# A change to a kernel

A Trainium2 kernel in raw Bass. Each change is traced through the code before it is run; then its result is given, and at the end why.

## The inputs

From the reference program:

~~~python
D_MODEL = 1024
BATCH = 1
SEQ = 256
DEPTH = 2
CHUNK = 64
N_A_LAYERS = DEPTH // 2
N_B_LAYERS = DEPTH - N_A_LAYERS
N_DENSE_LAYERS = (DEPTH + 1) // 2
N_MOE_LAYERS = DEPTH // 2
A_HEADS = 8
A_HEAD_DIM = D_MODEL // A_HEADS
A_WIDTH = A_HEADS * A_HEAD_DIM
A_CONV = 4
A_IN_COLS = 4 * A_WIDTH + 2 * A_HEADS
B_Q_HEADS = 16
B_KV_HEADS = 4
B_HEAD_DIM = 64
B_GROUP = B_Q_HEADS // B_KV_HEADS
WINDOW = 128
WINDOW_CHUNKS = WINDOW // CHUNK
BAND = (WINDOW_CHUNKS + 1) * CHUNK
REL_BUCKETS = 32
REL_MAX_DIST = 128
D_FF = 2816
N_EXPERTS = 8
TOP_K = 2
D_FF_EXPERT = 3584
MOE_BLOCK = 256
EPS = 1e-6
kernel_name = "hybrid_yoco_deltanet_swa_sink_moe"
_drawn_inputs = setup_inputs
def setup_inputs(seed: int = 0) -> dict:
    key = jax.random.key(seed)
    ks = iter(jax.random.split(key, 32))
    f32 = jnp.float32
    def nrm(shape, scale):
        return jax.random.normal(next(ks), shape, f32) * scale
    def gain(shape):
        return 1.0 + nrm(shape, 0.02)
    dt = jnp.exp(jax.random.uniform(next(ks), (N_A_LAYERS, A_HEADS), f32,
                                    math.log(1e-3), math.log(1e-1)))
    return {
        "x": nrm((BATCH, SEQ, D_MODEL), 1.0),
        "attn_norm_w": gain((DEPTH, D_MODEL)),
        "ffn_norm_w": gain((DEPTH, D_MODEL)),
        "a_w_in": nrm((N_A_LAYERS, D_MODEL, A_IN_COLS), D_MODEL ** -0.5),
        "a_conv_w": nrm((N_A_LAYERS, A_CONV, 3 * A_WIDTH), A_CONV ** -0.5),
        "a_a_log": jnp.log(jax.random.uniform(next(ks), (N_A_LAYERS, A_HEADS), f32, 1.0, 16.0)),
        "a_dt_bias": dt + jnp.log(-jnp.expm1(-dt)),
        "a_onorm_w": gain((N_A_LAYERS, A_HEAD_DIM)),
        "a_w_out": nrm((N_A_LAYERS, A_WIDTH, D_MODEL), A_WIDTH ** -0.5),
        "kv_norm_w": gain((D_MODEL,)),
        "w_kv": nrm((D_MODEL, 2 * B_KV_HEADS * B_HEAD_DIM), D_MODEL ** -0.5),
        "b_w_q": nrm((N_B_LAYERS, D_MODEL, B_Q_HEADS * B_HEAD_DIM), D_MODEL ** -0.5),
        "b_sinks": nrm((N_B_LAYERS, B_Q_HEADS), 0.5),
        "b_w_o": nrm((N_B_LAYERS, B_Q_HEADS * B_HEAD_DIM, D_MODEL), (B_Q_HEADS * B_HEAD_DIM) ** -0.5),
        "rel_bias": nrm((REL_BUCKETS, B_Q_HEADS), 0.5),
        "ffn_w_gate": nrm((N_DENSE_LAYERS, D_MODEL, D_FF), D_MODEL ** -0.5),
        "ffn_w_up": nrm((N_DENSE_LAYERS, D_MODEL, D_FF), D_MODEL ** -0.5),
        "ffn_w_down": nrm((N_DENSE_LAYERS, D_FF, D_MODEL), D_FF ** -0.5),
        "moe_router": nrm((N_MOE_LAYERS, D_MODEL, N_EXPERTS), D_MODEL ** -0.5),
        "moe_w_gate": nrm((N_MOE_LAYERS, N_EXPERTS, D_MODEL, D_FF_EXPERT), D_MODEL ** -0.5),
        "moe_w_up": nrm((N_MOE_LAYERS, N_EXPERTS, D_MODEL, D_FF_EXPERT), D_MODEL ** -0.5),
        "moe_w_down": nrm((N_MOE_LAYERS, N_EXPERTS, D_FF_EXPERT, D_MODEL), D_FF_EXPERT ** -0.5),
        "final_norm_w": gain((D_MODEL,)),
    }
def setup_inputs(seed=0):
    import zlib
    import numpy as np
    out = dict(_drawn_inputs(seed))
    spreads = {}
    factors = {'kv_norm_w': 4.477, 'b_sinks': 40.213, 'final_norm_w': 7.971}
    for name, (base, spread) in spreads.items():
        noise = np.random.default_rng([zlib.crc32(name.encode()), seed]).standard_normal(out[name].shape)
        drawn = base * np.exp(spread * noise) if base else spread * noise
        out[name] = __import__('jax').numpy.asarray(drawn.astype(out[name].dtype))
    for name, factor in factors.items():
        out[name] = (out[name] * factor).astype(out[name].dtype)
    return out
~~~

## The kernel

This version passes the check below. Parts that the changes do not touch are left out, as marked.

~~~python
import math
from contextlib import ExitStack
import numpy as np
import concourse.bass as bass
from concourse import mybir
F32 = mybir.dt.float32
F32R = mybir.dt.float32r
I32 = mybir.dt.int32
U32 = mybir.dt.uint32
ALU = mybir.AluOpType
ACT = mybir.ActivationFunctionType
AX = mybir.AxisListType
P = 128
T, D = 256, 1024
NT, KT = T // P, D // P
# ... lines 16 to 18 left out
JP = H // 2
# ... lines 20 to 26 left out
FF, FS = 2816, 256
E, TOPK = 8, 2
FE, ES = 3584, 512
NF, NE = FF // FS, FE // ES
# ... lines 31 to 96 left out
def trunk(nc, ins, consts, cat, out):
    ctx = ExitStack()
    with ctx:
# ... lines 100 to 110 left out
        xt = nc.alloc_sbuf_tensor_at("xt", [P, KT, T], F32, offset=xt0)
# ... lines 112 to 120 left out
        top_idx = sb("top_idx", [P, NT, 8], U32)
        slot_row = [sb(f"slot_row{k}", [P, 1], U32) for k in range(2)]
        ws0 = -(-nc.sbuf_base // 64) * 64
        ws = nc.alloc_sbuf_tensor_at("ws", [P, 28672], F32, offset=ws0)
        def rounded(name, words, at):
            return nc.alloc_sbuf_tensor_at(name, [P, words], F32R, offset=at)
        whi = [rounded(f"weights_hi{k}", 4096, ws0 + 4 * o_) for k, o_ in enumerate((20480, 16384, 8192))]
        wlo = [rounded(f"weights_lo{k}", 4096, ws0 + 4 * o_) for k, o_ in enumerate((24576, 12288, 4096))]
        first_chunk = nc.alloc_sbuf_tensor_at("first_chunk", [P, KT * ES], F32, offset=ws0 + 4 * 24576)
        qhi = [rounded(f"qkv_hi{k}", 4096, ws0 + 4 * o_) for k, o_ in enumerate((11776, 16896))]
        qlo = [rounded(f"qkv_lo{k}", 4096, slot0 + 4 * k * KT * 512) for k in range(3)]
        x0h = rounded("qkv_x_hi", KT * T, ws0 + 4 * 24064)
        x0l = rounded("qkv_x_lo", KT * T, xn0)
        last_hi = rounded("last_down_hi", 2048, ws0 + 4 * 18432)
        last_lo = rounded("last_down_lo", 2048, ws0 + 4 * 10240)
        last_hTh = rounded("last_hidden_hi", 512, ws0 + 4 * 14336)
        last_hTl = rounded("last_hidden_lo", 512, ws0 + 4 * 22528)
        hTh = rounded("hidden_hi", 512, ws0 + 4 * 1024)
        hTl = rounded("hidden_lo", 512, ws0 + 4 * 1536)
        end_hTh = rounded("end_hidden_hi", 512, xn0 + 4 * D)
# ... lines 141 to 146 stand in the diff
        xn_rows = nc.dram_tensor("xn_rows", (T + P, D), F32, kind="Internal").ap()
        h_rows = nc.dram_tensor("h_rows", (T + P, D), F32, kind="Internal").ap()
        bias_rows = nc.dram_tensor("bias_rows", (QH, RELS + 1), F32, kind="Internal")
        def K(name):
            o, n = cat[name]
            return cst[:, o:o + n]
        def view(t, off, *dims):
            n = 1
            for d in dims:
                n *= d
            v = t[:, off:off + n]
            if len(dims) == 2:
                return v.rearrange("p (a b) -> p a b", b=dims[1])
            if len(dims) == 3:
                return v.rearrange("p (a b c) -> p a b c", b=dims[1], c=dims[2])
            return v
        def rstd_of(k):
            return k if k < 3 else k - 1
        def many(ap, n):
            return ap.unsqueeze(1).to_broadcast([ap.shape[0], n, ap.shape[1]])
        def wide(ap, n):
            return ap.unsqueeze(2).to_broadcast([ap.shape[0], ap.shape[1], n])
        g8 = [view(s, 0, KT, 512) for s in slot]
# ... lines 170 to 193 left out
        S = view(ws, 27136, H, DH)
# ... lines 195 to 204 left out
        vS = view(ws, 5120, NT, T)
# ... lines 206 to 219 left out
        wcol = [view(sm, 372, KT), view(sm, 380, KT), view(ws, 28296, KT)]
# ... lines 221 to 266 left out
        loaded = [sem(f"loaded{k}") for k in range(3)]
        s_ss, s_rstd, s_xn, s_tp = sem("s_ss"), sem("s_rstd"), sem("s_xn"), sem("s_tp")
        s_xta, s_xtv = sem("s_xta"), sem("s_xtv")
        s_xth, s_xtl = sem("s_xth"), sem("s_xtl")
        q_hi, q_lo, q_lop, s_x0h, s_x0l = (sem(n) for n in ("q_hi", "q_lo", "q_lop", "s_x0h", "s_x0l"))
# ... lines 272 to 291 left out
        s_oss, s_orstd, s_fold = sem("s_oss"), sem("s_orstd"), sem("s_fold")
        s_wo_mm = sem("s_wo_mm")
        f_g, f_u, f_t, f_d = sem("f_g"), sem("f_u"), sem("f_t"), sem("f_d")
        f_act, f_hid, f_hT, f_hTl = sem("f_act"), sem("f_hid"), sem("f_hT"), sem("f_hTl")
        s_kmm, s_kT, s_vmm2, s_vS, s_qmm, s_qT = (sem(n) for n in ("s_kmm", "s_kT", "s_vmm2", "s_vS", "s_qmm", "s_qT"))
# ... lines 297 to 312 left out
        s_first, s_first_f = sem("s_first"), sem("s_first_f")
        PRE = [3, 3, 3]
        PRE_A = [n + NF for n in PRE]
        PRE_M = [PRE_A[0] + 1, PRE_A[1] + 2, PRE_A[2] + 1]
        w_in, conv_w = ins["a_w_in"], ins["a_conv_w"]
        NATIVE = {0: 0, 2: 1, 4: 2}
        first_gate = view(slot[1], KT * FS, KT, FS)
        class Mlp:
            def __init__(self, g, u, t, d, act, hid, hT, hTl, first, cols):
                self.g, self.u, self.t, self.d, self.act, self.hid, self.hT, self.hTl = g, u, t, d, act, hid, hT, hTl
                self.first, self.cols = first, cols
        ffn = Mlp(f_g, f_u, f_t, f_d, f_act, f_hid, f_hT, f_hTl, 0, KT * FS)
        moe = Mlp(m_g, m_u, m_t, m_d, m_act, m_hid, m_hT, m_hTl, NF, KT * ES)
# ... lines 326 to 331 left out
        def cols(w, c0, n):
            return w[:, c0:c0 + n].rearrange("(k p) n -> p k n", p=P)
        @block.sync
        def _(sp):
            sp.dma_start(h[:, :, :], ins["x"][0].rearrange("(t p) d -> p t d", p=P)).then_inc(s_x, 16)
            def load(k, dst, src, free=None, count=0):
                if free is not None:
                    sp.wait_ge(free, count)
                sp.dma_start(dst, src).then_inc(loaded[k], 16)
            sp.wait_ge(s_const, 16)
            for c in range(10):
                w, c0 = (w_in[0], 512 * COLS[c]) if c < 8 else (ins["a_w_out"][0], 512 * (c - 8))
                if c == 0:
                    sp.dma_start(g8[0][:, 0:4, :], cols(w[0:D // 2], c0, 512)).then_inc(s_w0, 16)
                    load(0, g8[0][:, 4:8, :], cols(w[D // 2:D], c0, 512))
                elif c < 3:
                    load(c, g8[c], cols(w, c0, 512))
                elif c < 9:
                    load(c % 3, g8[c % 3], cols(w, c0, 512), s_proj, 4 * (c - 3) + 4)
                else:
                    load(c % 3, g8[c % 3], cols(w, c0, 512), s_gate_mm, 2)
            wg, wu, wd = ins["ffn_w_gate"][0], ins["ffn_w_up"][0], ins["ffn_w_down"][0]
            gf = [view(s, 0, KT, FS) for s in slot]
            df = view(slot[2], 0, 2, D)
            def ffn_gu(k, w, s, free, count):
                load(k, gf[k], w[:, bass.ds(s * FS, FS)].rearrange("(k p) n -> p k n", p=P), free, count)
            def ffn_d(s, free, count):
                load(2, df, wd[bass.ds(s * FS, FS), :].rearrange("(k p) n -> p k n", p=P), free, count)
            ffn_gu(1, wu, 0, s_wmm, 2)
            sp.dma_start(first_gate, cols(wg, 0, FS)).then_inc(s_first_f, 16)
            ffn_gu(1, wu, 1, w_lo[1], 2)
            ffn_d(0, s_wo_mm, 3)
            ffn_gu(0, wg, 1, s_wo_mm, 4)
            with sp.Fori(2, NF) as s:
                ffn_gu(0, wg, s, w_lo[0], 2 * s)
                ffn_gu(1, wu, s, w_lo[1], 2 * s)
                ffn_d(s - 1, w_lo[2], 2 * s - 2)
            ffn_d(NF - 1, w_lo[2], 2 * NF - 2)
            load(0, g8[0], cols(ins["w_kv"], 0, 512), w_lo[0], 2 * NF)
            load(1, g8[1], cols(ins["b_w_q"][0], 0, 512), w_lo[1], 2 * NF)
            load(2, g8[2], cols(ins["b_w_q"][0], 512, 512), w_lo[2], 2 * NF)
            mg, mu, md = ins["moe_w_gate"][0], ins["moe_w_up"][0], ins["moe_w_down"][0]
            sp.wait_ge(f_g, NF)
            sp.dma_start(view(first_chunk, 0, KT, ES), cols(mg[0], 0, ES)).then_inc(s_first, 16)
            load(0, g8[0], cols(ins["b_w_o"][0], 0, 512), s_vmm2, 2)
            load(1, g8[1], cols(ins["b_w_o"][0], 512, 512), s_qmm, 2)
            load(2, d4[2], md[0][0:ES, :].rearrange("(k p) n -> p k n", p=P), s_qmm, 4)
            load(0, g8[0], cols(mg[0], ES, ES), s_aw, 3)
            load(1, g8[1], cols(mu[0], 0, ES), s_aw, 4)
            for t in range(NT):
                sp.wait_ge(s_h, 8 + 2 * t + 2)
                sp.dma_start(h_rows[t * P:(t + 1) * P, :], h[:, t, :]).then_inc(s_rows, 16)
            sp.dma_start(h_rows[T:T + P, :], h[:, 0, :]).then_inc(s_rows, 16)
            for t in range(NT):
                sp.wait_ge(s_xn, 4 * 3 + 2 * t + 2)
                sp.dma_start(xn_rows[t * P:(t + 1) * P, :], xn[:, t, :]).then_inc(s_rows, 16)
            sp.dma_start(xn_rows[T:T + P, :], xn[:, 0, :]).then_inc(s_rows, 16)
            load(1, g8[1], cols(mu[0], ES, ES), w_lo[1], 2 * NF + 2)
            sp.wait_ge(s_items, 1)
            n_more = sp.value_load(n_item[0:1, 0:1], min_val=E - 1, max_val=ITEMS - 1)
            def e_load(i, e, e1, last):
                def gu(k, w, x, f, s):
                    load(k, g8[k], w[bass.ds(x, 1), :, bass.ds(f * ES, ES)].rearrange("e (k p) n -> p (e k) n", p=P),
                         w_lo[k], s * 2 + 2 * NF)
                def dn(f, s):
                    load(2, d4[2],
                         md[bass.ds(e, 1), bass.ds(f * ES, ES), :].rearrange("e (k p) n -> p (e k) n", p=P),
                         w_lo[2], s * 2 + 2 * NF)
                with sp.Fori(2, NE) as f:
                    gu(0, mg, e, f, i * NE + f)
                    gu(1, mu, e, f, i * NE + f)
                    dn(f - 1, i * NE + (f - 1))
                if not last:
                    gu(0, mg, e1, 0, i * NE + NE)
                    gu(1, mu, e1, 0, i * NE + NE)
                if last:
                    load(0, d4[0],
                         md[bass.ds(e, 1), (NE - 1) * ES:FE, :].rearrange("e (k p) n -> p (e k) n", p=P),
                         w_lo[0], i * (2 * NE) + (2 * NE + 2 * NF))
                else:
                    dn(NE - 1, i * NE + (NE - 1))
                if not last:
                    gu(0, mg, e1, 1, i * NE + (NE + 1))
                    gu(1, mu, e1, 1, i * NE + (NE + 1))
                    load(2, d4[2],
                         md[bass.ds(e1, 1), 0:ES, :].rearrange("e (k p) n -> p (e k) n", p=P),
                         w_lo[2], i * (2 * NE) + (2 * NE + 2 * NF))
            with sp.Fori(0, n_more) as i:
                e = sp.value_load(e_item[0:1, bass.ds(i, 1)], min_val=0, max_val=E - 1)
                e1 = sp.value_load(e_item[0:1, bass.ds(i + 1, 1)], min_val=0, max_val=E - 1)
                e_load(i, e, e1, False)
            e = sp.value_load(e_item[0:1, bass.ds(n_more, 1)], min_val=0, max_val=E - 1)
            e_load(n_more, e, e, True)
            for t in range(NT):
                for q in range(2):
                    sp.wait_ge(s_xn, 4 * 4 + 2 * t + q + 1)
                    sp.dma_start(out[0, t * P:(t + 1) * P, q * 512:(q + 1) * 512],
                                 xn[:, t, q * 512:(q + 1) * 512]).then_inc(s_out, 16)
            sp.wait_ge(s_out, 16 * 2 * NT)
        @block.gpsimd
        def _(pool):
# ... lines 433 to 454 left out
            for c in range(6):
                pool.wait_ge(q_hi, 2 * c + 2 if c else 1)
                w_ = slice(2048, 4096) if c else slice(0, 2048)
                pool.tensor_tensor(qlo[c % 3][:, w_], slot[c % 3][:, w_], qhi[(c + 1) % 2][:, w_].bitcast(F32),
                                   ALU.subtract).then_inc(q_lop, 1)
# ... lines 460 to 502 left out
        def _(act):
# ... lines 504 to 510 left out
            def square(k, t, q, h_done=None, count=0):
                if h_done is not None:
                    act.wait_ge(h_done, count)
                act.activation(sq_junk[:, 2 * t + q, :], h[:, t, q * 512:(q + 1) * 512], ACT.Square, scale=D ** -0.5,
# ... lines 515 to 519 left out
            def turned(k, groups=range(4)):
                if k not in NATIVE:
                    for g in groups:
                        t, q = divmod(g, 2)
                        act.wait_ge(s_tp, 4 * rstd_of(k) + g + 1)
                        act.activation(view(xth, 0, KT, T)[:, 4 * q:4 * q + 4, t * P:(t + 1) * P],
                                       bank[6 + q][:, :].rearrange("p (a b) -> p a b", b=P),
                                       ACT.Copy).then_inc(s_xth, 1)
                    return
                for g in (g for g in groups if g % 2 == 0):
                    act.wait_ge(s_tp, 4 * rstd_of(k) + g + 1)
                    act.activation(xt[:, 0:4, (g // 2) * P:(g // 2 + 1) * P],
                                   bank[6][:, :].rearrange("p (a b) -> p a b", b=P), ACT.Copy).then_inc(s_xta, 1)
            def q_round(c, j):
                if j == 0 or c == 0:
                    act.wait_ge(loaded[c % 3], 16 * (c // 3 + 1))
# ... lines 536 to 538 left out
                act.activation(qhi[(c + 1) % 2][:, w_], slot[c % 3][:, w_], ACT.Copy).then_inc(q_hi, 1)
# ... lines 540 to 550 left out
            act.activation(qhi[1][:, 0:2048], slot[0][:, 0:2048], ACT.Copy).then_inc(q_hi, 1)
            turned(0, (2, 3))
            for t in range(NT):
                act.wait_ge(s_xta, t + 1)
                act.wait_ge(s_xtv, t + 1)
                act.activation(view(x0h, 0, KT, T)[:, :, t * P:(t + 1) * P], xt[:, :, t * P:(t + 1) * P],
                               ACT.Copy).then_inc(s_x0h, 1)
# ... lines 558 to 562 left out
            def first_tap(n):
# ... lines 564 to 573 left out
                act.activation(conv[:, n % 2, :], bank[n % 4][:, 0:T], ACT.Copy,
                               scale=cw[:, 72 + ct:73 + ct]).then_inc(s_tap, 1)
# ... lines 576 to 582 left out
            act.activation(beta, tail[:, :, 0:JP], ACT.Exp, scale=-1.0).then_inc(s_bexp, 1)
# ... lines 584 to 614 left out
            for lv in range(1, LEVELS):
                for g in range(2):
                    n = 2 * lv + g
                    act.wait_ge(s_X, n + 1)
                    act.activation(xs[:, g * 8:(g + 1) * 8, :], bank[g][:, :].rearrange("p (a b) -> p a b", b=C),
                                   ACT.Copy).then_inc(s_xs, 1)
            for g in range(2):
                act.wait_ge(s_wmm, g + 1)
                for par in range(2):
                    act.activation(wT[:, 8 * g:8 * g + 8, par, :], bank[2 + par][:, :].rearrange("p (a b) -> p a b", b=C),
                                   ACT.Copy).then_inc(s_w, 1)
# ... lines 626 to 629 left out
            for n in range(1, NC):
# ... lines 631 to 634 left out
                for j in range(JP):
                    a = act.activation(o2[:, j, :], bank[2][:, j * DH:(j + 1) * DH], ACT.Copy,
                                       scale=egq[:, n * JP + j:n * JP + j + 1])
# ... lines 638 to 641 left out
            def w_round(m, k, s, freed=None, count=0, to=None):
                n = m.cols // 2
                hi = whi[k] if to is None else to
                seen = {0: PRE[0], 1: PRE[1], 2: PRE[2]}[k] if m is ffn else PRE_M[k]
                act.wait_ge(loaded[k], s * 16 + 16 * (seen + 1))
                if freed is not None:
                    act.wait_ge(freed, count)
                for j in range(2):
                    act.activation(hi[:, j * n:(j + 1) * n], slot[k][:, j * n:(j + 1) * n],
                                   ACT.Copy).then_inc(w_hi[k], 1)
# ... lines 652 to 655 left out
            for j in range(2):
                act.activation(view(whi[0], 1024 * j, 4, FS), first_gate[:, 4 * j:4 * j + 4, :],
                               ACT.Copy).then_inc(w_hi[0], 1)
# ... lines 659 to 667 left out
            def hid_round(m, s, to=hTh):
                act.wait_ge(m.t, s + 1)
                act.activation(to[:, :], bank[2][:, :], ACT.Copy).then_inc(m.hT, 1)
            def f_hid_round(s, last=False):
# ... lines 672 to 674 left out
                act.activation((last_hTh if last else hTh)[:, :], hid, ACT.Copy).then_inc(f_hT, 1)
# ... lines 676 to 685 left out
                if more:
                    w_round(m, 1, s + 1, m.u, s + 1)
                if extra is not None:
                    extra()
                if down:
                    w_round(m, 2, s, m.d, s)
            silu(ffn, 0, True)
            w_round(ffn, 0, 1, to=whi[0][:, 2048:4096])
            w_round(ffn, 1, 1, f_u, 1)
            w_round(ffn, 2, 0)
            silu(ffn, 1)
            hid_round(ffn, 0)
            w_round(ffn, 0, 2, f_g, 2)
            w_round(ffn, 1, 2, f_u, 2)
            w_round(ffn, 2, 1, f_d, 1)
            with act.Fori(2, NF - 1) as s:
                rounds(ffn, s)
            rounds(ffn, NF - 1, more=False, down=False)
            w_round(ffn, 2, NF - 1, to=last_hi)
            f_hid_round(NF - 1, True)
# ... lines 706 to 721 stand in the diff
            own, other = (view(bank[b], 0, 2, T) for b in (0, 1))
            for par in range(2):
                act.activation(kT4[par * C:par * C + C, :, par, :], own[par * C:par * C + C, :, :], ACT.Copy)
            act.wait_ge(s_kmm, 2)
            for par in range(2):
                a = act.activation(kT4[C - par * C:P - par * C, :, par, :], other[C - par * C:P - par * C, :, :],
                                   ACT.Copy)
            a.then_inc(s_kT, 1)
            def queries(g):
                act.wait_ge(s_qmm, g + 1)
                act.activation(qT2[:, 2 * g:2 * g + 2, :], bank[3 + g % 2][:, :].rearrange("p (a b) -> p a b", b=T),
                               ACT.Copy, scale=HD ** -0.5).then_inc(s_qT, 1)
            def exps(g):
                b = g % 2
                act.wait_ge(s_sub, g + 1)
                for n in range(NC):
                    k0, k1 = max(0, n - 2) * C, (n + 1) * C
                    for j in range(2):
                        r = 2 * n + j
                        act.activation(sc[b][:, r, k0:k1], sc[b][:, r, k0:k1], ACT.Exp, bias=nmx[b][:, r:r + 1],
# ... lines 742 to 747 left out
            for g in range(PAIRS // 2):
                for n in range(NC):
# ... lines 750 to 755 left out
                    if nk == 1 or w == P:
                        act.activation(dst[0:w, 0:2 * nk, :], src[0:w, 0:2 * nk, :], ACT.Copy).then_inc(s_pTc, 2)
                    else:
                        act.activation(dst[:, 0:2, :], src[:, 0:2, :], ACT.Copy).then_inc(s_pTc, 1)
                        act.activation(dst[0:w, 2:4, :], src[0:w, 2:4, :], ACT.Copy).then_inc(s_pTc, 1)
# ... lines 761 to 764 left out
            act.wait_ge(s_first, 16)
            for j in range(2):
                w_ = slice(2048 * j, 2048 * j + 2048)
                act.activation(whi[0][:, w_], first_chunk[:, w_], ACT.Copy).then_inc(w_hi[0], 1)
# ... lines 769 to 774 left out
            def gathered(n):
                for q in range(2):
                    act.wait_ge(m_gath, n * 2 + (q + 1))
                    act.activation(xeh[:, q * 512:(q + 1) * 512], bank[5 + q][:, :], ACT.Copy).then_inc(m_X, 1)
            def turned_back():
                act.wait_ge(m_Pt, 1)
                act.activation(PT, bank[7][:, 0:T], ACT.Copy).then_inc(m_PT, 1)
            def out_half(i, last=False):
                act.wait_ge(m_d, i * NE + NE)
                act.wait_ge(m_free, i + 1)
                if last:
                    act.activation(ye[:, 0:512], bank[3][:, :], ACT.Copy).then_inc(m_PT, 1)
                else:
                    act.wait_ge(m_now, i + 1)
                    act.activation(ye[:, 0:512], bank[3][:, :], ACT.Copy, scale=w_now).then_inc(m_y, 1)
# ... lines 790 to 815 left out
        def _(dve):
# ... lines 817 to 834 left out
            def turned(k, tiles=range(NT)):
                for g in (2 * t + 1 for t in tiles):
                    dve.wait_ge(s_tp, 4 * rstd_of(k) + g + 1)
                    dve.tensor_copy(xt[:, 4:8, (g // 2) * P:(g // 2 + 1) * P],
                                    bank[7][:, :].rearrange("p (a b) -> p a b", b=P)).then_inc(s_xtv, 1)
            norm_xn(0)
            turned(0)
            def q_rest(c, j):
                dve.wait_ge(q_hi, 2 * c + j + 1)
                w_ = slice(2048 * j, 2048 * j + 2048)
                dve.tensor_tensor(qlo[c % 3][:, w_], slot[c % 3][:, w_], qhi[(c + 1) % 2][:, w_].bitcast(F32),
                                  ALU.subtract).then_inc(q_lo, 1)
            for t in range(NT):
                dve.wait_ge(s_x0h, t + 1)
                v = lambda x: view(x, 0, KT, T)[:, :, t * P:(t + 1) * P]
                dve.tensor_tensor(v(x0l), xt[:, :, t * P:(t + 1) * P], v(x0h).bitcast(F32),
                                  ALU.subtract).then_inc(s_x0l, 1)
            q_rest(0, 1)
            dve.wait_ge(s_cwt, 1)
            for i in range(3):
                dve.tensor_copy(wcol[i], bank[7][:, 96 + KT * i:96 + KT * i + KT])
# ... lines 856 to 941 left out
            for g in range(2):
                us = slice(8 * g, 8 * g + 8)
                link(dve.tensor_tensor(tT[:, us, :], eye, um[0][:, us, :], ALU.subtract))
# ... lines 945 to 949 left out
            for lv in range(LEVELS):
                for g in range(2):
                    us = slice(8 * g, 8 * g + 8)
                    if lv == 0:
                        dve.wait_ge(s_X, g + 1)
                        dve.tensor_tensor(tm[:, us, :], eye, bank[g][:, :].rearrange("p (a b) -> p a b", b=C),
                                          ALU.subtract).then_inc(s_T, 1)
                    else:
                        dve.wait_ge(s_DD, 2 * (lv - 1) + g + 1)
                        if lv < LEVELS - 1:
                            t_ = half_cols(tm[:, us, :], lv, 0)
                            link(dve.tensor_tensor(t_, t_, half_cols(bank[2 + g][:, :].rearrange("p (a b) -> p a b", b=C),
                                                                     lv, 0), ALU.subtract))
                        t_ = half_cols(tT[:, us, :], lv, 1)
                        dve.tensor_tensor(t_, t_, half_cols(bank[[4, 6][g]][:, :].rearrange("p (a b) -> p a b", b=C),
                                                            lv, 1), ALU.subtract).then_inc(s_T, 1)
# ... lines 966 to 986 left out
            def gate_out(n):
                tok = slice(n * C, n * C + C)
                dve.wait_ge(s_otp, n + 1)
                dve.scalar_tensor_tensor(out=xt[:, :, tok], in0=bank[turned_to[n]][:, :].rearrange("p (h c) -> p h c", c=C),
                                         scalar=onorm[:, 0:1], in1=gT[:, :, tok], op0=ALU.mult,
                                         op1=ALU.mult).then_inc(s_ot, 1)
            for n in range(1, NC):
                for hf in range(2):
                    js = slice(2 * hf, 2 * hf + 2)
                    dve.wait_ge(s_vmm, 2 * (n - 1) + hf + 1)
                    dve.tensor_tensor(vnew[:, js, :], u[:, n * JP + 2 * hf:n * JP + 2 * hf + 2, :],
                                      bank[hf][:, 0:2 * DH].rearrange("p (a b) -> p a b", b=DH),
                                      ALU.subtract).then_inc(s_v, 1)
# ... lines 1000 to 1024 left out
            dve.tensor_tensor(router[:, :, :], router[:, :, :], wide(wcol[2], E), ALU.mult).then_inc(s_cw, 1)
# ... lines 1026 to 1033 left out
            def w_rest(m, k, s, hi=None, to=None):
                n = m.cols // 2
                hi, to = (whi[k], wlo[k]) if to is None else (hi, to)
                for j in range(2):
                    dve.wait_ge(w_hi[k], s * 2 + (2 * m.first + j + 1))
                    c = slice(j * n, j * n + n)
                    dve.tensor_tensor(to[:, c], slot[k][:, c], hi[:, c].bitcast(F32),
                                      ALU.subtract).then_inc(w_lo[k], 1)
# ... lines 1042 to 1044 left out
            def x_rest(t):
                for q in range(2):
                    dve.wait_ge(s_xth, 2 * t + q + 1)
                    v = lambda x: view(x, 0, KT, T)[:, 4 * q:4 * q + 4, t * P:(t + 1) * P]
                    dve.tensor_tensor(v(xtl), bank[6 + q][:, :].rearrange("p (a b) -> p a b", b=P),
                                      v(xth).bitcast(F32), ALU.subtract).then_inc(s_xtl, 1)
# ... lines 1051 to 1054 left out
            for j in range(2):
                dve.wait_ge(w_hi[0], j + 1)
                dve.tensor_tensor(view(wlo[0], 1024 * j, 4, FS), first_gate[:, 4 * j:4 * j + 4, :],
                                  view(whi[0], 1024 * j, 4, FS).bitcast(F32), ALU.subtract).then_inc(w_lo[0], 1)
# ... lines 1059 to 1069 left out
            def hid_rest(m, s, hi=hTh, to=hTl):
                dve.wait_ge(m.hT, s + 1)
                dve.tensor_tensor(to[:, :], bank[2][:, :], hi[:, :].bitcast(F32), ALU.subtract).then_inc(m.hTl, 1)
            def f_hid_rest(s, hi=hTh, to=hTl):
                dve.wait_ge(f_hT, s + 1)
                dve.wait_ge(f_hid, s + 1)
                dve.tensor_tensor(to[:, :], hid, hi[:, :].bitcast(F32), ALU.subtract).then_inc(f_hTl, 1)
# ... lines 1077 to 1093 left out
                    w_rest(m, 2, s)
            w_rest(ffn, 0, 1, whi[0][:, 2048:4096], wlo[0][:, 2048:4096])
            hidden(ffn, 0, True)
            w_rest(ffn, 1, 1)
            w_rest(ffn, 2, 0)
            hid_rest(ffn, 0)
            w_rest(ffn, 0, 2)
            hidden(ffn, 1)
            w_rest(ffn, 1, 2)
            w_rest(ffn, 2, 1)
            for g in range(2):
                turned_bias(g)
            dve.tensor_copy(sink[0:C, :], sinkrow[0:C, 0:QH:2])
            link(dve.tensor_copy(sink[C:P, :], sinkrow[C:P, 1:QH:2]))
            with dve.Fori(2, NF - 1) as s:
                rests(ffn, s)
            rests(ffn, NF - 1, more=False, down=False)
            w_rest(ffn, 2, NF - 1, last_hi, last_lo)
            f_hid_rest(NF - 1, last_hTh, last_hTl)
            for t in range(NT):
                add_h(t, f_d, NF - 1, (5, 6, 3, 4), 4)
# ... lines 1115 to 1126 stand in the diff
            def masked_scores(g):
                b = g % 2
                if g >= 2:
                    dve.wait_ge(s_pt, 4 * (g - 1))
                for n in range(NC):
                    k0, k1 = max(0, n - 2) * C, (n + 1) * C
                    L, b0 = k1 - k0, (2 * C if n == 0 else C if n == 1 else 0)
                    dve.wait_ge(s_sc, 4 * g + max(n, 1) + 1)
                    for j in range(2):
                        r, c0 = 2 * n + j, score_at[n][1] + j * L
                        i_ = dve.tensor_tensor_reduce(out=sc[b][:, r, k0:k1], in0=bank[score_at[n][0]][:, c0:c0 + L],
                                                      in1=bias[:, 2 * g + j, b0:b0 + L], scale=1.0,
                                                      scalar=sink[:, 2 * g + j:2 * g + j + 1], op0=ALU.add, op1=ALU.max,
                                                      accum_out=mxa[b][:, r:r + 1])
                    i_.then_inc(s_scb, 1)
                dve.wait_ge(s_scb, 4 * g + 4)
                link(dve.tensor_scalar(nmx[b], mxa[b], -1.0, None, ALU.mult))
                dve.tensor_tensor(esk[b].rearrange("p (n j) -> p n j", j=2), nmx[b].rearrange("p (n j) -> p n j", j=2),
                                  many(sink[:, 2 * g:2 * g + 2], NC), ALU.add).then_inc(s_sub, 1)
            def weights(g):
                b = g % 2
# ... lines 1148 to 1168 left out
            for j in range(2):
                dve.wait_ge(w_hi[0], 2 * NF + j + 1)
                w_ = slice(2048 * j, 2048 * j + 2048)
                dve.tensor_tensor(wlo[0][:, w_], first_chunk[:, w_], whi[0][:, w_].bitcast(F32),
                                  ALU.subtract).then_inc(w_lo[0], 1)
# ... lines 1174 to 1194 left out
            dve.tensor_tensor(gt[:, :, 1], top8[:, :, 1], top8[:, :, 0], ALU.subtract).then_inc(s_gd, 1)
# ... lines 1196 to 1201 left out
            dve.tensor_tensor(slot_rhs[:, :, 0], K("token"), pos[:, :, 0], ALU.subtract).then_inc(m_P, 1)
# ... lines 1203 to 1211 left out
            def one_hot(n):
# ... lines 1213 to 1216 left out
                dve.tensor_tensor(slot_rhs[:, :, 0], K("token"), posc, ALU.subtract).then_inc(m_P, 1)
# ... lines 1218 to 1228 left out
            def gathered(n):
                for q in range(2):
                    dve.wait_ge(m_X, n * 2 + (q + 1))
                    c = slice(q * 512, (q + 1) * 512)
                    dve.tensor_tensor(xel[:, c], bank[5 + q][:, :], xeh[:, c].bitcast(F32),
                                      ALU.subtract).then_inc(m_Xl, 1)
# ... lines 1235 to 1305 left out
        def _(pe):
            ident = K("ident")
            def turn(k, tiles=range(NT)):
                for t in tiles:
                    for q in range(2):
# ... lines 1311 to 1314 left out
                        if t and k in NATIVE:
                            pe.wait_ge((s_xta, s_xtv)[q], 2 * NATIVE[k] + 1)
# ... lines 1317 to 1323 left out
            def ready(k):
                if k in NATIVE:
                    pe.wait_ge(s_xta, 2 * NATIVE[k] + 2)
                    pe.wait_ge(s_xtv, 2 * NATIVE[k] + 2)
# ... lines 1328 to 1332 left out
            def tail_columns(n):
                for kt in range(KT):
                    for hp in range(2):
                        m = pe.matmul(tail[hp * C:hp * C + C, n, :], xt[:, kt, n * C:n * C + C],
# ... lines 1337 to 1347 left out
            def product(dst, ah, al, bh, bl, start, stop):
                pe.matmul(dst, ah, bh, start=start, stop=False, skip_group_check=True)
                pe.matmul(dst, ah, bl, start=False, stop=False, skip_group_check=True)
                return pe.matmul(dst, al, bh, start=False, stop=stop, skip_group_check=True)
            def qkv_tile(c, j, half):
                wh, wl = view(qhi[(c + 1) % 2], 0, KT, 512), view(qlo[c % 3], 0, KT, 512)
                xh_, xl_ = view(x0h, 0, KT, T), view(x0l, 0, KT, T)
                col = slice(j * P, (j + 1) * P)
                for kt in range(4 * half, 4 * half + 4):
                    m = product(bank[j][:, 0:T], wh[:, kt, col], wl[:, kt, col], xh_[:, kt, :], xl_[:, kt, :],
# ... lines 1358 to 1360 left out
            def qkv(c):
                if c == 0:
                    pe.wait_ge(s_x0l, 2)
                    for half in range(2):
                        pe.wait_ge((q_lop, q_lo)[half], 1)
# ... lines 1366 to 1368 left out
                for j in range(4):
                    pe.wait_ge(s_conv, 4 * (c - 1) + j + 1)
                    for half in range(2):
                        if j == 0:
                            pe.wait_ge((q_lo, q_lop)[half], c + 1)
                        qkv_tile(c, j, half)
            def gate(c, t):
                pe.wait_ge(loaded[c % 3], 16 * (c // 3 + 1))
# ... lines 1377 to 1379 left out
                for hh in range(2):
                    for kt in range(KT):
                        m = pe.matmul(b[:, hh * T:hh * T + T], g8[c % 3][:, kt, (2 * t + hh) * P:(2 * t + hh + 1) * P],
                                      xt[:, kt, :], start=kt == 0, stop=kt == KT - 1)
# ... lines 1384 to 1555 left out
            def project(t, slots, counts, banks, done, halves=range(2)):
                for q in halves:
                    pe.wait_ge(loaded[slots[q]], 16 * counts[q])
                    for kt in range(KT):
                        m = pe.matmul(bank[banks[q]][:, :], xt[:, kt, t * P:(t + 1) * P], g8[slots[q]][:, kt, :],
# ... lines 1561 to 1574 left out
            def f_tile(k, s, t):
                wh, wl = view(whi[k], 0, KT, FS), view(wlo[k], 0, KT, FS)
                for kt in range(KT):
# ... lines 1578 to 1580 left out
                    m = product(bank[k][:, t * FS:(t + 1) * FS], xh[:, kt, c], xl[:, kt, c], wh[:, kt, :],
                                wl[:, kt, :], kt == 0, kt == KT - 1)
                return m
            def f_proj(k, s, done, free, at=0):
                wh, wl = view(whi[k], at, KT, FS), view(wlo[k], at, KT, FS)
                pe.wait_ge(w_lo[k], s * 2 + 2)
                pe.wait_ge(free, s)
                for ft in range(2):
                    for kt in range(KT):
                        c = slice(ft * P, (ft + 1) * P)
                        m = product(bank[k][:, ft * T:(ft + 1) * T], wh[:, kt, c], wl[:, kt, c], xh[:, kt, :],
# ... lines 1592 to 1606 left out
            def f_down(s, start, stop):
                pe.wait_ge(f_hTl, s + 1)
                pe.wait_ge(w_lo[2], s * 2 + 2)
                wh, wl = (view(last_hi if stop else whi[2], 0, 2, D), view(last_lo if stop else wlo[2], 0, 2, D))
                hh_, hl_ = (last_hTh, last_hTl) if stop else (hTh, hTl)
                for t in range(NT):
                    for ft in range(2):
                        for q in range(2):
                            c, b = slice((2 * ft + t) * P, (2 * ft + t + 1) * P), slice(q * 512, (q + 1) * 512)
                            m = product(acc[2 * t + q][:, :], hh_[:, c], hl_[:, c], wh[:, ft, b], wl[:, ft, b],
# ... lines 1617 to 1628 left out
            f_tile(0, 0, 1).then_inc(f_g, 1)
            f_tile(1, 0, 1).then_inc(f_u, 1)
            pe.wait_ge(s_browc, 1)
            f_proj(0, 1, f_g, f_act, 2048)
# ... lines 1633 to 1638 left out
            with pe.Fori(2, NF) as s:
                f_proj(0, s, f_g, f_act)
                f_proj(1, s, f_u, f_hid)
                f_down(s - 1, False, False)
            f_down(NF - 1, False, True)
            turn_bias(2)
            turn_bias(3)
            turn(2, [0])
            for t in range(NT):
                if t:
                    pe.wait_ge(s_bias, 4)
                pe.wait_ge(s_xta, 2 * NATIVE[2] + t + 1)
                pe.wait_ge(s_xtv, 2 * NATIVE[2] + t + 1)
                pe.wait_ge(s_fold, 1)
                tok = slice(t * P, (t + 1) * P)
                for j in range(2):
                    for kt in range(KT):
                        m = pe.matmul(bank[0][:, j * T + t * P:j * T + (t + 1) * P], g8[0][:, kt, j * P:(j + 1) * P],
                                      xt[:, kt, tok], start=kt == 0, stop=kt == KT - 1, skip_group_check=True)
                if t:
                    m.then_inc(s_kmm, 1)
                else:
                    turn(2, [1])
                vm = bank[(5, 2)[t]]
                for kt in range(KT):
                    m = pe.matmul(vm[:, 0:T], xt[:, kt, tok],
                                  g8[0][:, kt, KVH * HD:2 * KVH * HD], start=kt == 0, stop=kt == KT - 1)
                m.then_inc(s_vmm2, 1)
# ... lines 1667 to 1684 stand in the diff
                for n in range(NC):
                    k0, k1 = max(0, n - 2) * C, (n + 1) * C
                    L, (b, c0) = k1 - k0, score_at[n]
                    if g and n != 1:
                        pe.wait_ge(s_scb, 4 * (g - 1) + max(n, 1) + 1)
                    for j in range(2):
                        for hp in range(2):
                            r = slice(hp * C, hp * C + C)
                            m = pe.matmul(bank[b][r, c0 + j * L:c0 + (j + 1) * L], qT2[r, 2 * g + j, n * C:(n + 1) * C],
                                          kT2[r, g, k0:k1], start=True, stop=True)
                    m.then_inc(s_sc, 1)
            def values(g):
                for n in range(NC):
                    m_ = 4 * g + n
                    nk, w = 1 if n < 2 else 2, C if n % 2 == 0 else P
                    pe.wait_ge(s_p, m_ + 1)
                    if m_ >= 2:
                        pe.wait_ge(s_pTc, 2 * (m_ - 1))
                    for kk in range(nk):
                        rows_ = w if kk == nk - 1 else P
# ... lines 1705 to 1711 left out
            def heads(g, n):
# ... lines 1713 to 1717 left out
                for j in range(2):
                    for kk in range(nk):
                        for hp in range(2):
                            rows_ = w if kk == nk - 1 else P
                            m = pe.matmul(bank[5][hp * C:hp * C + C, j * T + n * C:j * T + (n + 1) * C],
                                          vS[0:rows_, kk, g * HD:(g + 1) * HD],
                                          pT[m_ % 2][0:rows_, 2 * kk + j, hp * C:hp * C + C],
                                          start=kk == 0, stop=kk == nk - 1)
                if n == NC - 1:
                    m.then_inc(s_pv, 1)
            def merge(t, kts, halves=range(2)):
                first, last = kts[0] == 0, kts[-1] == KT - 1
                for q in halves:
                    if first:
                        pe.wait_ge(loaded[q], 16 * (PRE_A[q] + 2))
                    for kt in kts:
                        m = pe.matmul(bank[2 * t + q][:, :], oT[:, kt, t * P:(t + 1) * P], g8[q][:, kt, :],
                                      start=first and kt == kts[0], stop=last and kt == kts[-1],
                                      skip_group_check=True)
                    if last:
                        m.then_inc(s_aw, 1)
# ... lines 1739 to 1744 stand in the diff
            scores(1)
            values(0)
            query(3)
            scores(2)
            values(1)
            scores(3)
            values(2)
            pe.wait_ge(s_scb, 16)
            pe.wait_ge(s_qT, 4)
            pe.wait_ge(s_oT2, 2)
            merge(0, range(4))
            pe.wait_ge(s_oT2, 3)
            merge(0, range(4, 6))
            values(3)
            merge(1, range(2), [0])
            pe.wait_ge(s_oT2, 4)
            merge(0, range(6, 8))
            merge(1, range(2, 8), [0])
            turn(4, [0])
            merge(1, range(4), [1])
            pe.wait_ge(s_cw, 2)
            for t in range(NT):
# ... lines 1767 to 1769 left out
                pe.wait_ge(s_xta, 2 * NATIVE[4] + t + 1)
                pe.wait_ge(s_xtv, 2 * NATIVE[4] + t + 1)
                for kt in range(KT):
                    for par in range(2):
                        m = pe.matmul(bank[4][par * C:par * C + C, t * E:(t + 1) * E],
                                      xt[:, kt, t * P + par * C:t * P + par * C + C], router[:, kt, :],
# ... lines 1776 to 1825 left out
            def e_proj(k, s, done, free=None, rows=None):
                if free is not None:
                    pe.wait_ge(free, s)
                wh, wl = view(whi[k], 0, KT, ES), view(wlo[k], 0, KT, ES)
                for kt in range(KT):
                    if kt % 4 == 0 and rows is not None:
                        pe.wait_ge(rows, kt // 4 + 1)
                    if kt % 4 == 0:
                        pe.wait_ge(w_lo[k], s * 2 + (2 * NF + kt // 4 + 1))
                    m = product(bank[k][:, :], eh[:, kt, :], el[:, kt, :], wh[:, kt, :], wl[:, kt, :],
# ... lines 1836 to 1842 left out
            def e_last(s):
                pe.wait_ge(m_hTl, s + 1)
                wh, wl = view(whi[0], 0, 4, D), view(wlo[0], 0, 4, D)
                for q in range(2):
                    for j in range(4):
                        if j % 2 == 0:
                            pe.wait_ge(w_lo[0], s * 2 + (2 + 2 * NF + j // 2 + 1))
                        c, b = slice(j * P, (j + 1) * P), slice(q * 512, (q + 1) * 512)
                        m = product(bank[3 + q][:, :], end_hTh[:, c], end_hTl[:, c], wh[:, j, b], wl[:, j, b],
                                    False, j == 3)
                    m.then_inc(m_d, 1)
            def e_down(s, start, stop, between=None):
                k = 2
                pe.wait_ge(m_hTl, s + 1)
                wh, wl = view(whi[k], 0, 4, D), view(wlo[k], 0, 4, D)
                for j in range(4):
                    if j == 2 and between is not None:
                        between()
                    if j % 2 == 0:
                        pe.wait_ge(w_lo[k], s * 2 + (2 * NF + j // 2 + 1))
                    for q in range(2):
                        c, b = slice(j * P, (j + 1) * P), slice(q * 512, (q + 1) * 512)
                        m = product(bank[3 + q][:, :], hTh[:, c], hTl[:, c], wh[:, j, b], wl[:, j, b],
# ... lines 1866 to 1920 left out
~~~

## The check

Each version is built for the chip and then run in the instruction-level simulator with its race detector on. The run must end, and the outputs must be finite and agree with the reference within bounds. A version can fail by a data race, a semaphore race, a deadlock, NaN or inf, wrong values, a read of memory that it has not written, or a refusal by the build. The simulator fills memory that was never written with NaN and refuses most reads of bytes that still belong to an earlier tile.

## Change 1, to the kernel above

~~~diff
--- before.py
+++ after.py
@@ -141,6 +141,8 @@
         end_hTl = rounded("end_hidden_lo", 512, xn0 + 4 * (D + 512))
         xth = rounded("x_hi", KT * T, xt0)
         xtl = rounded("x_lo", KT * T, ws0 + 4 * 2048)
+        xqh = rounded("query_x_hi", KT * T, ws0 + 4 * 18432)
+        xql = rounded("query_x_lo", KT * T, ws0)
         xeh = rounded("expert_x_hi", KT * P, xt0)
         xel = rounded("expert_x_lo", KT * P, xt0 + 4 * KT * P)
         bank = [ctx.enter_context(nc.psum_tensor(f"bank{k}", [P, 512], F32)) for k in range(8)]
@@ -706,16 +708,32 @@
             def fold(i):
                 act.wait_ge(loaded[i], 16 * (PRE_A[i] + 1))
                 for kt in range(KT):
-                    a = act.activation(g8[i][:, kt, :], g8[i][:, kt, :], ACT.Copy, scale=wcol[min(i, 1)][:, kt:kt + 1])
+                    a = act.activation(g8[i][:, kt, :], g8[i][:, kt, :], ACT.Copy, scale=wcol[0][:, kt:kt + 1])
                 a.then_inc(s_fold, 1)
+            def query_fold(i, kts):
+                if kts[0] == 0:
+                    act.wait_ge(loaded[1 + i], 16 * (PRE_A[1 + i] + 1))
+                to = view((whi[0], wlo[0])[i], 0, KT, 512)
+                for kt in kts:
+                    a = act.activation(to[:, kt, :], g8[1 + i][:, kt, :], ACT.Copy, scale=wcol[1][:, kt:kt + 1])
+                a.then_inc(q_hi, 1)
+            def query_x(t):
+                act.wait_ge(s_xta, 2 * NATIVE[2] + t + 1)
+                act.wait_ge(s_xtv, 2 * NATIVE[2] + t + 1)
+                act.activation(view(xqh, 0, KT, T)[:, :, t * P:(t + 1) * P], xt[:, :, t * P:(t + 1) * P],
+                               ACT.Copy).then_inc(s_x0h, 1)
             act.wait_ge(s_cw, 1)
             fold(0)
             squares(2, s_h, 4, [0])
             turned(2, [0])
             squares(2, s_h, 4, [1])
-            fold(1)
+            query_x(0)
+            query_fold(0, range(4))
             turned(2, [2])
-            fold(2)
+            query_x(1)
+            query_fold(0, range(4, 8))
+            query_fold(1, range(4))
+            query_fold(1, range(4, 8))
             act.wait_ge(s_kmm, 1)
             act.activation(kN.rearrange("p a b -> p (a b)"), bank[0][:, :], ACT.Copy).then_inc(s_kT, 1)
             kT4 = kT2.rearrange("p (j par) t -> p j par t", par=2)
@@ -1115,12 +1133,32 @@
                 if t:
                     turned(2, [0])
                 norm_x(2, t)
+            def query_x_rest(t):
+                dve.wait_ge(s_x0h, 2 + t + 1)
+                v = lambda x: view(x, 0, KT, T)[:, :, t * P:(t + 1) * P]
+                dve.tensor_tensor(v(xql), xt[:, :, t * P:(t + 1) * P], v(xqh).bitcast(F32),
+                                  ALU.subtract).then_inc(s_x0l, 1)
+            def query_rest(i, kts):
+                dve.wait_ge(q_hi, 12 + 2 * i + kts[0] // 4 + 1)
+                hi, to = view((whi[0], wlo[0])[i], 0, KT, 512), view(qlo[1 + i], 0, KT, 512)
+                for kt in kts:
+                    a = dve.scalar_tensor_tensor(out=to[:, kt, :], in0=g8[1 + i][:, kt, :], scalar=wcol[1][:, kt:kt + 1],
+                                                 in1=hi[:, kt, :].bitcast(F32), op0=ALU.mult, op1=ALU.subtract)
+                a.then_inc(q_lo, 1)
+            def values_kept(t):
+                dve.wait_ge(s_vmm2, t + 1)
+                dve.tensor_copy(vS[:, t, :], bank[(5, 2)[t]][:, 0:T]).then_inc(s_vS, 1)
             for g in range(2, 4):
                 turned_bias(g)
+            query_x_rest(0)
             turned(2, [1])
-            for t in range(NT):
-                dve.wait_ge(s_vmm2, t + 1)
-                dve.tensor_copy(vS[:, t, :], bank[(5, 2)[t]][:, 0:T]).then_inc(s_vS, 1)
+            query_rest(0, range(4))
+            query_x_rest(1)
+            values_kept(0)
+            query_rest(0, range(4, 8))
+            values_kept(1)
+            query_rest(1, range(4))
+            query_rest(1, range(4, 8))
             dve.wait_ge(s_bias, 4)
             for k in range(2):
                 link(dve.memset(sc[k][:, 6:8, 0:C], 0.0))
@@ -1667,18 +1705,21 @@
             pe.wait_ge(s_kT, 1)
             pe.matmul(bank[1][:, :], K("swap"), kN.rearrange("p a b -> p (a b)"),
                       start=True, stop=True).then_inc(s_kmm, 1)
-            pe.wait_ge(s_vS, 2)
             def query(g):
-                k = 1 + g // 2
-                if g % 2 == 0:
-                    pe.wait_ge(s_fold, k + 1)
+                i = g // 2
+                wh, wl = view((whi[0], wlo[0])[i], 0, KT, 512), view(qlo[1 + i], 0, KT, 512)
+                xh_, xl_ = view(xqh, 0, KT, T), view(xql, 0, KT, T)
+                if g == 0:
+                    pe.wait_ge(s_x0l, 4)
                 if g >= 2:
                     pe.wait_ge(s_qT, g - 1)
                 for j in range(2):
                     c = slice((2 * (g % 2) + j) * P, (2 * (g % 2) + j + 1) * P)
                     for kt in range(KT):
-                        m = pe.matmul(bank[3 + g % 2][:, j * T:(j + 1) * T], g8[k][:, kt, c], xt[:, kt, :],
-                                      start=kt == 0, stop=kt == KT - 1)
+                        if g % 2 == 0 and j == 0 and kt % 4 == 0:
+                            pe.wait_ge(q_lo, 6 + 2 * i + kt // 4 + 1)
+                        m = product(bank[3 + g % 2][:, j * T:(j + 1) * T], wh[:, kt, c], wl[:, kt, c], xh_[:, kt, :],
+                                    xl_[:, kt, :], kt == 0, kt == KT - 1)
                 m.then_inc(s_qmm, 1)
             def scores(g):
                 pe.wait_ge(s_qT, g + 1)
@@ -1739,6 +1780,7 @@
             query(0)
             query(1)
             pe.wait_ge(s_bias, 4)
+            pe.wait_ge(s_vS, 2)
             pe.wait_ge(s_kT, 2)
             scores(0)
             query(2)
~~~

### Trace

1. The hunks, in order:
   - Allocation: `xqh`, 2048 words at ws word 18432, and `xql`, 2048 words at ws word 0.
   - ACT: `fold` keeps only `fold(0)`. `query_fold(i, kts)` writes `whi[0]` or `wlo[0]` and increments `q_hi`. `query_x(t)` writes `xqh` and increments `s_x0h`.
   - DVE: `query_x_rest` writes `xql` (`s_x0l`), `query_rest` writes `qlo[1+i]` (`q_lo`), and `values_kept` replaces the `s_vmm2`/`s_vS` loop.
   - PE: `query` uses three products per tile and waits on `s_x0l` and `q_lo`. The wait `s_vS, 2` moves from before the queries to before `scores(0)`.

2. The map of ws in words:
   - `whi` is at 20480, 16384 and 8192, and `wlo` at 24576, 12288 and 4096, each 4096 words long.
   - The dense layer uses `KT * FS` = 2048 words of each.
   - `last_hi` is 18432–20479, `last_lo` 10240–12287, `last_hTh` 14336–14847, and `last_hTl` 22528–23039.
   - `hTh` is 1024–1535, `hTl` 1536–2047, and `xtl` 2048–4095.
   - `first_chunk` is `KT * ES` = 8·512 = 4096 words at 24576, so 24576–28671, the same bytes as all of `wlo[0]`.

3. Does `xqh` overwrite `last_hi` while it is still needed? PE's `f_down(NF - 1, False, True)` reads `last_hi` and precedes `turn(2, [0])` on PE. `query_x(0)` waits for `s_xta` and `s_xtv` at 2·1+0+1 = 3, and those come from copies that wait on `s_tp` of that turn. The Trainium skill's TensorE page says matmuls complete in program order. The chain closes this alias.

4. Does `xql` overwrite `hTh`/`hTl`? Their last reader is `f_down` for s = NF-2 = 9, since the last one uses `last_hTh` and `last_hTl`. It precedes the same turn, and `query_x_rest(0)` waits for `s_x0h` 3, which `query_x(0)` gives. That is ordered too. Whether an omitted view covers words 0–2047 or 18432–20479 cannot be told from the printed lines.

5. Do the semaphore counts match?
   - The input projections give `q_hi` two increments for each of six chunks, 12. `query_rest` waits for 13, 14, 15 and 16, and four `query_fold` calls give them.
   - `s_x0h` stands at 2 after the first use. The new waits are 3 and 4.
   - `s_x0l` likewise goes from 2 to 4, which `query(0)` awaits.
   - `q_lo` stands at 6, the value PE's `qkv(5)` needs. The new waits are 6+2i+kt//4+1 = 7, 8 and 9, 10. All are reached.

6. Can the new order lock up?
   - ACT runs `turned(2,[0])`, `query_x(0)`, `query_fold(0, range(4))`, then `turned(2,[2])`. The fold needs `loaded[1]` at 16·15. Slot 1 had 3 early loads and 11 FFN loads, so `b_w_q` is the 15th, and its SP wait `w_lo[1], 22` is met by the FFN.
   - DVE runs `query_x_rest(0)`, `turned(2,[1])`, `query_rest(0, range(4))`, then `query_x_rest(1)`. PE reaches `turn(2, [1])` after its first K products, which need only `s_fold` 1 and token tile 0.
   - `values_kept(0)` and `values_kept(1)` wait on V products that need `s_xta`, `s_xtv` 4 and `s_bias` 4. The `turned_bias` calls come before them. No cycle shows.

7. Is the removed `s_vS` wait needed before `query(0)`? Queries write banks 3 and 4, while V occupies banks 5 and 2. `s_vS` 2 is still awaited before `scores(0)`. The printed query writes touch neither V bank, so this move is harmless.

8. Is the in-place low part safe? If `qlo[1+i]` shares its slot's bytes, ACT must have read the slot first, and the `q_hi` wait ensures that. SP's refills wait for `s_qmm` 2 (slot 1) and 4 (slot 2), after the products. The reads of `whi[0]` by queries 0 and 1 end before ACT rounds the expert chunk, since ACT's `queries` waits on `s_qmm`. The operands are SBUF views with a [P, 1] scalar, legal for ACT and DVE. The matmul halves are F32R like the existing ones.

9. Is `wlo[0]` free for the high half of query chunk 1? `query_fold(1, range(4))` and `query_fold(1, range(4, 8))` write `view(wlo[0], 0, KT, 512)`, words 24576–28671. SP still has `sp.wait_ge(f_g, NF)` and then `sp.dma_start(view(first_chunk, 0, KT, ES), cols(mg[0], 0, ES)).then_inc(s_first, 16)`, which fills those very words with expert 0's first gate chunk.

10. Does anything order the two? SP issues `load(2, ...)` for `b_w_q` once `w_lo[2]` reaches 22, then passes `f_g` ≥ 11, then issues the `first_chunk` DMA. ACT's fold waits only for `loaded[2]` at 16·15, the preceding DMA. The only printed ACT wait on `s_first` comes after attention, just before `whi[0]` is rounded. The skill's DMA page says completion is not FIFO per issuing engine and that only the full semaphore count shows landed data. So the DMA's write and ACT's write are unordered. SP does not wait on `q_hi`, `q_lo` or `s_qmm` before issuing it either. DVE's `query_rest(1, ...)` and PE's `query(2)`, `query(3)` also read these bytes with no order against the DMA.

11. Could either arrival order be harmless? If the DMA lands first, ACT overwrites the expert gate weights, and later `act.activation(whi[0][:, w_], first_chunk[:, w_], ...)` rounds folded query weights instead, giving wrong values. If it lands last, it destroys the query high half before or during PE's reads. Before the change, the printed lines used `wlo[0]` next only in the in-place `first_chunk` subtraction, after `w_hi[0]`. The conflict is new.

12. Weighing: the counts close and no lockup shows. The 4096-word overlap of `wlo[0]` and `first_chunk` is unordered on every schedule. The race detector should meet it at the query fold, well before outputs are compared. The forecast is a data race between the SP DMA into `first_chunk` and the accesses to `wlo[0]` for the second query chunk.

Verdict before the run: it fails with a data race (chance of passing: 3 in 100).

### Result

The version failed with a data race.

~~~text
RaceCondition: Single-core race (core 0)
WRITE(weights_lo0_58) without proper synchronization with prior op WRITE(first_chunk_61) that updates s_first to 16, but this WRITE only waited on s_first >= 0. The prior op is SDMA packets on HWDGE queue of SP (qSPDynamicHW) engines 0,1,2,3,4,5,6,7,8,9,10,11,12,13,14,15 (#48 on engine 0).
Prior Instruction I-153 :  SP DMACopy wait:S[f_g]>=11 out=[dt.float32@first_chunk_61_set:[[4096, 128], [512, 8], [1, 512]]] in=[dt.float32@in_moe_w_gate_set:[[3584, 128], [458752, 8], [1, 512]]] queue=qSPDynamicHW mode=Copy oob_is_err=True cce_op=AluOpType.bypass single_packet=False ant_dge_precooked=True  update:S[s_first]+=16
Current Instruction I-906 : ACT Activation wait:S[loaded2]>=240 out=[dt.float32r@weights_lo0_58_set:[[4096, 128], [1, 512]]] in=[dt.float32@weights2_51_set:[[4096, 128], [1, 512]], 0, dt.float32@sm_set+380:[[832, 128], [1, 1]], 0] func=ActivationFunctionType.Copy 
~~~

## Trying a fix

Steps 9 to 11 found it: `first_chunk_61` is the SP DMA waiting only `f_g>=11`, and `weights_lo0_58` is `query_fold(1, ...)`, waiting only `loaded2>=240`. With these placements the repair must hold the DMA until `s_qmm` 4; the fold cannot wait for it instead, as its data would be lost.

~~~diff
--- before.py
+++ after.py
@@ -375,8 +375,8 @@
             mg, mu, md = ins["moe_w_gate"][0], ins["moe_w_up"][0], ins["moe_w_down"][0]
             sp.wait_ge(f_g, NF)
-            sp.dma_start(view(first_chunk, 0, KT, ES), cols(mg[0], 0, ES)).then_inc(s_first, 16)
             load(0, g8[0], cols(ins["b_w_o"][0], 0, 512), s_vmm2, 2)
             load(1, g8[1], cols(ins["b_w_o"][0], 512, 512), s_qmm, 2)
             load(2, d4[2], md[0][0:ES, :].rearrange("(k p) n -> p k n", p=P), s_qmm, 4)
+            sp.dma_start(view(first_chunk, 0, KT, ES), cols(mg[0], 0, ES)).then_inc(s_first, 16)
             load(0, g8[0], cols(mg[0], ES, ES), s_aw, 3)
             load(1, g8[1], cols(mu[0], 0, ES), s_aw, 4)
~~~

The wait for `s_qmm` 4 in the slot 2 load now precedes the DMA. PE's fourth query follows every `q_lo` and `q_hi` it needs, so all ACT, DVE and PE accesses to the borrowed `wlo[0]` are over. No count changes, and `query(3)` needs nothing from `s_first`, so no lockup is expected. The remaining risk is an attention buffer in left-out lines that overlaps `xqh`, `xql` or `whi[0]`, hidden by this first stop. Chance of passing: 85 in 100.

The patched version passed the check.

The pass confirms that holding the `first_chunk` DMA behind the last query removes the reported race and hides no second fault that the check finds; the patched version was not run on a chip. It cures the fault and keeps the whole change. It gives up the overlap of this DMA with the projections of keys, values and queries. The `f_g` wait, left in place, is now implied for the DMA.

## Why change 1 failed

A DMA into borrowed bytes has to be ordered after their last user. The Trainium skill's DMA page gives the completion semaphore as the ordering for landed data; here the engines' accesses before the DMA need a wait at its issuer, SP. The `f_g` wait was enough while the dense gate product was the last reader of `wlo[0]`. A chip would be exposed too: it could round folded query weights as expert weights, or corrupt the queries.

The trace in hindsight. The forecast of the trace was right. Step 10 decided it: "ACT's fold waits only for `loaded[2]` at 16·15", with step 9 supplying the shared words.

Step 2 is false where it says that the dense layer uses 2048 words "of each": the second gate chunk goes to `whi[0][:, 2048:4096]` and `wlo[0][:, 2048:4096]`, so that layer uses all 4096 words of these two. Its product comes before `f_g` 11, so the forecast does not change.

Step 6 is false where it says `values_kept(0)` and `values_kept(1)` "wait on V products that need `s_xta`, `s_xtv` 4 and `s_bias` 4". For t = 0 the wait is 2·1+0+1 = 3, with no `s_bias` wait; only t = 1 needs 4 and 4.

Step 11 is false in "If it lands last, it destroys the query high half before or during PE's reads": landing after `query(3)` is harmless, the order the repair enforces.

Step 4 left unseen views open, and step 8 took slot sharing only as a condition. The patched version keeps these placements, and the check reported no fault there.

To carry over. When a change reuses a scratch buffer over a longer interval, list every write, by a DMA or an engine, into any alias of those bytes. Check that a write whose data is needed after the new use is ordered after the new last access, not only the old one, and that the new use itself is ordered after the last access to the data held there before. The order may come from a wait at the writer or through other waits and program order.
